# A change to a kernel

A Trainium2 kernel in raw Bass. Each change is traced through the code before it is run; then its result is given, and at the end why.

## The inputs

From the reference program:

~~~python
D_MODEL = 1024
BATCH = 1
SEQ = 256
DEPTH = 2
DEC_BATCH = 8
DEC_SEQ = 4
PAST_LEN = 2048
PAGE_SIZE = 128
D_MIX = D_MODEL
D_A = D_MIX // 4
D_B = D_MIX // 4
D_C = D_MIX // 4
D_D = D_MIX - D_A - D_B - D_C
CONV_A_W = 31
CONV_C_W = 3
CHUNK = 128
N_HEADS_B = 4
HD_B = D_B // N_HEADS_B
POOL_WINDOWS = (2, 4, 8, 16)
N_POOL_GROUPS = 4
POOL_GC = D_D // N_POOL_GROUPS
POOL_PAST = 15
D_IN = 2 * D_A + 2 * D_B + 3 * D_C + D_D
SPLIT_POINTS = (D_A, 2 * D_A, 2 * D_A + D_B, 2 * D_A + 2 * D_B, 2 * D_A + 2 * D_B + D_C,
                2 * D_A + 2 * D_B + 2 * D_C, 2 * D_A + 2 * D_B + 3 * D_C)
D_FF = (7 * D_MODEL) // 2
N_EXPERTS = 8
TOP_K = 2
MOE_BLOCK = 128
N_DENSE = (DEPTH + 1) // 2
N_MOE = DEPTH // 2
ALPHA = (2.0 * DEPTH) ** 0.25
BETA = (8.0 * DEPTH) ** -0.25
LN_EPS = 1e-5
kernel_name = "hymba_conv_gmlp_pool_deepnorm_decode"
~~~

The reference program's inputs, by name, type and shape:

~~~text
x_prompt: float32 [1, 256, 1024]
x_sample: float32 [8, 4, 1024]
state_conv_a: float32 [2, 8, 30, 256]
state_conv_c: float32 [2, 8, 2, 256]
state_pool_d: float32 [2, 8, 15, 256]
ln_in_g: float32 [1024]
ln_in_b: float32 [1024]
w_in: float32 [2, 1024, 2048]
conv_a_w: float32 [2, 31, 256]
conv_a_b: float32 [2, 256]
ln_a_g: float32 [2, 256]
ln_a_b: float32 [2, 256]
ln_v_g: float32 [2, 256]
ln_v_b: float32 [2, 256]
w_s: float32 [2, 4, 128, 128]
b_s: float32 [2, 4, 128]
conv_c_w: float32 [2, 3, 256]
w_pool: float32 [2, 4, 64, 64]
pool_scale: float32 [2, 256]
w_out: float32 [2, 1024, 1024]
ln_mix_g: float32 [2, 1024]
ln_mix_b: float32 [2, 1024]
w_ff_gate: float32 [1, 1024, 3584]
w_ff_up: float32 [1, 1024, 3584]
w_ff_down: float32 [1, 3584, 1024]
w_router: float32 [1, 1024, 8]
w_e_gate: float32 [1, 8, 1024, 3584]
w_e_up: float32 [1, 8, 1024, 3584]
w_e_down: float32 [1, 8, 3584, 1024]
ln_ffn_g: float32 [2, 1024]
ln_ffn_b: float32 [2, 1024]
~~~

## The kernel

This version passes the check below. Parts that the changes do not touch are left out, as marked.

~~~python
from contextlib import ExitStack
import numpy as np
import concourse.bass as bass
from concourse import mybir
ALU = mybir.AluOpType
ACT = mybir.ActivationFunctionType
AX_X = mybir.AxisListType.X
F32 = mybir.dt.float32
F32R = mybir.dt.float32r
I32 = mybir.dt.int32
P = 128
DEPTH, D_MODEL, SEQ, DEC_BATCH, DEC_SEQ = 2, 1024, 256, 8, 4
N_SAMPLE = DEC_BATCH * DEC_SEQ
TOKENS = SEQ + N_SAMPLE
KB = D_MODEL // P
MB = 2
TAPS_A, TAPS_C, POOL_PAST = 31, 3, 15
PAST_A, PAST_C = TAPS_A - 1, TAPS_C - 1
HEADS, CHUNK = 4, 128
D_FF, N_EXPERTS = 3584, 8
FB = D_FF // P
ALPHA = (2.0 * DEPTH) ** 0.25
LN_EPS = 1e-5
TT = 3
TILE_ROWS = [P, P, TOKENS - 2 * P]
# ... lines 26 to 30 left out
GC = 512
# ... lines 32 to 35 left out
W = 128
MAX_EXTRA = 2 * TOKENS // (W + 1)
LEVELS = (TOKENS - 1) // W
CAND = LEVELS * N_EXPERTS
N_ITEMS = N_EXPERTS + MAX_EXTRA + 1
LEN_A = PAST_A + SEQ + DEC_BATCH * (PAST_A + DEC_SEQ)
LEN_C = PAST_C + SEQ + DEC_BATCH * (PAST_C + DEC_SEQ)
# ... lines 43 to 55 left out
LNS = ["in", "v0", "a0", "mix0", "ffn0", "v1", "a1", "mix1", "ffn1"]
LN_BLOCKS = {n: (MB if n[0] in "va" else KB) for n in LNS}
LN_AT = {n: sum(LN_BLOCKS[m] for m in LNS[:i]) for i, n in enumerate(LNS)}
def vec_at(name, layer=None):
    if layer is None:
        return {"ln_in_g": 0, "ln_in_b": KB}[name]
    at = 2 * KB + layer * VEC_LAYER
# ... lines 63 to 68 left out
    at = 0
# ... lines 70 to 74 left out
def build(nc, t_in, t_out):
    ctx = ExitStack()
    with ctx:
        def sb(name, shape, dt=F32):
            return ctx.enter_context(nc.sbuf_tensor(name, shape, dt))
        def sem(name):
            return ctx.enter_context(nc.semaphore(name))
# ... lines 82 to 84 left out
        x_hi = sb("x_hi", [P, KB, TOKENS], F32R)
        x_lo = sb("x_lo", [P, KB, TOKENS], F32R)
# ... lines 87 to 89 left out
        a_lo = ad_lo[:, 0:GB * W].rearrange("p (f n) -> p f n", f=GB)
        h = sb("h", [P, KB, TOKENS])
        r = sb("r", [P, KB, TOKENS])
        ybuf = sb("ybuf", [P, KB * TOKENS])
# ... lines 94 to 100 stand in the diff
        ones_mix = sb("ones_mix", [P, P])
        ones_model = sb("ones_model", [P, P])
        ws_t = sb("ws_t", [P, DEPTH, HEADS, CHUNK])
        ws_s = sb("ws_s", [N_SAMPLE, DEPTH, HEADS, N_SAMPLE])
        bs = sb("bs", [P, DEPTH, MB, TOKENS])
        w_pool = sb("w_pool", [P, DEPTH, MB, P])
        w_router = sb("w_router", [P, KB, N_EXPERTS])
# ... lines 108 to 111 left out
        table = sb("table", [1, 1 + MAX_EXTRA], I32)
        bank = [ctx.enter_context(nc.psum_tensor(f"bank{i}", [P, 512], F32)) for i in range(8)]
        def part(buf, at, *dims):
            n = int(np.prod(dims))
            v = buf[:, at:at + n]
            if len(dims) == 2:
                v = v.rearrange("p (a b) -> p a b", a=dims[0])
            if len(dims) == 3:
                v = v.rearrange("p (a b c) -> p a b c", a=dims[0], b=dims[1])
            return v, at + n
        at = 0
        acc_a, at = part(work, at, MB, TOKENS)
        sig, at = part(work, at, MB, TOKENS)
        gv, at = part(work, at, MB, TOKENS)
        vn, at = part(work, at, MB, TOKENS)
        gu, at = part(work, at, MB, TOKENS)
        cc, at = part(work, at, MB, TOKENS)
        sq_s, at = part(work, at, MB, TOKENS)
        acc_c, at = part(work, at, MB, LEN_C)
        sum_a, at = part(work, at, MB, LEN_D)
        sum_b, at = part(work, at, MB, LEN_D)
        v_tok, at = part(work, at, TT, MB * P)
# ... lines 134 to 137 left out
        diag_l, _ = part(ybuf, 0, TT, P)
        diag_s = sq_s.rearrange("p b t -> p (b t)")[:, 0:TT * P].rearrange("p (t n) -> p t n", t=TT)
        n_prod = DEC_BATCH * DEC_SEQ * TAPS_A
        prod_s = [ybuf[:, b * n_prod:(b + 1) * n_prod].rearrange("p (s l t) -> p s l t", s=DEC_BATCH, l=DEC_SEQ)
                  for b in range(MB)]
# ... lines 143 to 158 stand in the diff
        chosen, at = part(ybuf, at, TT, N_EXPERTS)
        cand_pos, at = part(ybuf, at, TT, CAND)
        cand_gate, at = part(ybuf, at, TT, CAND)
        col, at = part(ybuf, at, 8, TT)
        counts, at = part(ybuf, at, N_EXPERTS)
        is_extra, at = part(ybuf, at, CAND)
        extra_rank, at = part(ybuf, at, CAND)
        picked, at = part(ybuf, at, MAX_EXTRA, CAND)
        tmp, at = part(ybuf, at, max(MAX_EXTRA, CAND) * CAND)
        tab_f, at = part(ybuf, at, 1 + MAX_EXTRA)
        assert at <= KB * TOKENS
        def const(name, dims=None):
            a, n = cst_at(name)
            v = cst[:, a:a + n]
            return v.rearrange("p (a b) -> p a b", a=dims) if dims else v
        ident = const("ident")
        before = const("before")
# ... lines 176 to 181 left out
        ln_mean, ln_xc, ln_sq, ln_var = sem("ln_mean"), sem("ln_xc"), sem("ln_sq"), sem("ln_var")
        ln_ve, ln_rs, ln_xn, ln_out = sem("ln_ve"), sem("ln_rs"), sem("ln_xn"), sem("ln_out")
        ln_spread = sem("ln_spread")
        z_ready, z_act, z_dve = sem("z_ready"), sem("z_act"), sem("z_dve")
        conv_a, conv_c = sem("conv_a"), sem("conv_c")
        v_turned, v_tok_act = sem("v_turned"), sem("v_tok_act")
        mixed_b, b_sum, y_b = sem("mixed_b"), sem("b_sum"), sem("y_b")
        pool_step, mapped_d, y_d = sem("pool_step"), sem("mapped_d"), sem("y_d")
        proj_ready, r_ready = sem("proj_ready"), sem("r_ready")
        gate_ready, up_ready, silu_done, act_done = (sem("gate_ready"), sem("up_ready"),
# ... lines 192 to 199 stand in the diff
        chunk_done = sem("chunk_done")
        act_hi_done, act_lo_done = sem("act_hi_done"), sem("act_lo_done")
        in_hi_done, in_lo_done = sem("in_hi_done"), sem("in_lo_done")
        prods, summed_s = sem("prods"), sem("summed_s")
        hi_done, lo_done = sem("hi_done"), sem("lo_done")
        sel_ready, sel_w_ready, gathered = sem("sel_ready"), sem("sel_w_ready"), sem("gathered")
        x_hi_done, x_lo_done = sem("x_hi_done"), sem("x_lo_done")
        sel_turned, scat_ready = sem("sel_turned"), sem("scat_ready")
        e_silu, e_act, a_turned = sem("e_silu"), sem("e_act"), sem("a_turned")
        a_hi_done, a_lo_done = sem("a_hi_done"), sem("a_lo_done")
        y_lo_done, y_hi_done, scattered, added = (sem("y_lo_done"), sem("y_hi_done"), sem("scattered"),
                                            sem("added"))
# ... lines 212 to 223 left out
        for layer in range(DEPTH):
# ... lines 225 to 237 left out
        START = len(stream)
# ... lines 239 to 256 left out
        def before_split(p):
            return [(kind, g) for g in range(E_GROUPS) for kind, at in (
                ("silu", item_place["up", g, 1] + 2),
                ("act", item_place["up", g, 1] + 3),
                ("parts", item_place["gate", g + 1, 1] + 3 if g + 1 < E_GROUPS else CPI),
            ) if min(at, CPI) == p]
        SCATTER_BANKS = [2, 6, 7, 1, 4, 5, 3, 2]
        CUT_AHEAD = 2
# ... lines 265 to 270 stand in the diff
            xt = t_in["x_t"].rearrange("(k p) t -> p k t", p=P)
            for half in range(2):
                sp.dma_start(h[:, 4 * half:4 * half + 4, :], xt[:, 4 * half:4 * half + 4, :]).then_inc(x_in, 16)
            sp.dma_start(vec[:, :], t_in["vec"]).then_inc(vec_in, 16)
            sp.dma_start(cst[:, :], t_in["cst"]).then_inc(cst_in, 16)
            for c, (src, _, _) in enumerate(stream):
                if c >= SLOTS:
                    sp.wait_ge(lo_done, c - SLOTS + 1)
# ... lines 279 to 281 left out
            def load_item(i, expert):
                for p, (kind, g, half) in enumerate(item_chunks):
# ... lines 284 to 286 left out
                    if kind == "down":
                        rows = GC // 2
                        at = g * GC + half * rows
                        src = w[bass.ds(expert, 1), at:at + rows, :]
                        slot = down_of(c)
                    else:
                        rows = D_MODEL // 2
                        src = w[bass.ds(expert, 1), half * rows:(half + 1) * rows, g * GC:(g + 1) * GC]
                        slot = ring[c % SLOTS][:, :].rearrange("p (k n) -> p k n", n=GC)
                    src = src.rearrange("e (k p) n -> p (e k) n", p=P)
                    sp.dma_start(slot, src).then_inc(ring_in[c % SLOTS], 16)
            with sp.Fori(0, N_EXPERTS) as i:
                load_item(i, i)
            sp.wait_ge(table_ready, 1)
            n_items = sp.value_load(table[0:1, 0:1], min_val=N_EXPERTS, max_val=N_EXPERTS + MAX_EXTRA)
            with sp.If(n_items > N_EXPERTS):
                with sp.Fori(N_EXPERTS, n_items) as i:
                    expert = sp.value_load(table[0:1, bass.ds(i - (N_EXPERTS - 1), 1)],
# ... lines 305 to 314 stand in the diff
            def ln_sums(name, x, sq, weights, ready):
# ... lines 316 to 322 stand in the diff
                    pe.wait_ge(ln_sq, LN_AT[name] + b + 1)
                    last = mm(bank[7][:, 0:TOKENS], weights[:, :], sq[:, b, :], start=(b == 0), stop=(b == nb - 1))
                last.then_inc(ln_var, 1)
                yield
# ... lines 327 to 329 left out
                for t in range(TT):
                    rows = TILE_ROWS[t]
# ... lines 332 to 335 left out
            def large_ln(name, ready):
                for _ in ln_sums(name, r if name != "in" else h, sq_l, ones_model, ready):
                    pass
# ... lines 339 to 460 left out
            large_ln("in", lambda b: None)
            c = mixer(0, 0)
            large_ln("mix0", lambda b: pe.wait_ge(r_ready, b + 1))
            c = dense(c)
# ... lines 465 to 484 stand in the diff
                    mm(bank[1][:, t * 8:t * 8 + 8], (before if s == t else ones)[:, :], chosen[:, s, :],
                       start=(s == 0), stop=(s == t))
            for s in range(TT):
                last = mm(bank[1][:, 24:32], ones[:, :], chosen[:, s, :], start=(s == 0), stop=(s == TT - 1))
            last.then_inc(pos_ready, 1)
            def gather(n, half):
# ... lines 491 to 500 stand in the diff
                for n, (x, w) in enumerate(((hi, w_hi), (hi, w_lo), (lo, w_hi))):
# ... lines 502 to 515 stand in the diff
                        p = item_place[kind, g, half]
                        if kind == "gate" and g == 0:
                            pe.wait_ge(x_lo_done, i * 2 + half + 1)
# ... lines 519 to 525 stand in the diff
                    pe.wait_ge(e_act, i * E_GROUPS + g + 1)
                    for f in range(GB):
                        last = nc.tensor.transpose(bank[6][:, f * W:(f + 1) * W], gate_e[:, g % 2, f * P:(f + 1) * P],
# ... lines 529 to 543 left out
                hidden("gate", 0)
                pe.wait_ge(sel_w_ready, i + 1)
# ... lines 546 to 552 stand in the diff
                              start=(t == 0), stop=(t == TT - 1))
                last.then_inc(sel_turned, 1)
# ... lines 555 to 567 left out
                pe.wait_ge(x_lo_done, i * 2 + 3)
                for d in range(KB):
                    if d % 4 == 0:
                        pe.wait_ge(y_lo_done, i * 2 + d // 4 + 1)
                    if d == 6:
                        pe.wait_ge(x_lo_done, i * 2 + 4)
                    if d == 7:
                        pe.wait_ge(added, (i + 1) * KB + 1)
# ... lines 576 to 583 stand in the diff
            def v_at(name, layer, b):
                a = vec_at(name, layer) + b
                return vec[:, a:a + 1]
            def ln_squares(name, x, sq):
                for b in range(LN_BLOCKS[name]):
                    act.wait_ge(ln_xc, LN_AT[name] + b + 1)
                    A(sq[:, b, :], x[:, b, :], ACT.Square).then_inc(ln_sq, 1)
# ... lines 591 to 662 left out
            def large_ln(name, g, bias, cut_after=False):
                x = h if name == "in" else r
                ln_squares(name, x, sq_l)
                if name == "in":
                    cut(0)
                    cut(1)
                for b in range(KB):
                    act.wait_ge(ln_xn, LN_AT[name] + b + 1)
                    A(h[:, b, :], x[:, b, :], ACT.Identity, scale=vec[:, g + b:g + b + 1],
                      bias=vec[:, bias + b:bias + b + 1]).then_inc(ln_out, 1)
                    if cut_after and b:
                        act.wait_ge(ln_out, LN_AT[name] + b)
                        cut_rows(h, [b - 1])
                if cut_after:
                    act.wait_ge(ln_out, LN_AT[name] + KB)
                    cut_rows(h, [KB - 1])
# ... lines 679 to 696 left out
            for g in range(GROUPS):
                for f in range(FPC * g, FPC * (g + 1)):
# ... lines 699 to 701 left out
                    A(ad_hi[:, f % 2 * TOKENS:(f % 2 + 1) * TOKENS], act_d[:, f, :], ACT.Copy).then_inc(act_hi_done, 1)
                if g:
                    cut(DOWN_AT + g + 2)
            cut(DOWN_AT + GROUPS + 2)
            large_ln("ffn0", vec_at("ln_ffn_g", 0), vec_at("ln_ffn_b", 0), True)
# ... lines 707 to 727 stand in the diff
                            act.wait_ge(chunk_done, i * CPI + SPLIT + item_place["gate", g, 1] + 1)
                            if g >= 2:
                                act.wait_ge(a_turned, i * E_GROUPS + g - 1)
                            A(gate_e[:, g % 2, :], bank[2 * (g % 2)][:, :], ACT.Silu).then_inc(e_silu, 1)
                        if kind == "parts":
                            act.wait_ge(a_turned, i * E_GROUPS + g + 1)
                            A(a_hi, bank[6][:, :].rearrange("p (f n) -> p f n", f=GB),
                              ACT.Copy).then_inc(a_hi_done, 1)
                        if kind == "act" and g == 0:
                            act.wait_ge(sel_turned, i + 1)
                            A(scat[:, :], bank[7][:, 0:TOKENS], ACT.Copy)
                            A(slot_gate[:, :], bank[7][:, TOKENS:TOKENS + 1], ACT.Copy).then_inc(scat_ready, 1)
                    if CUT_AHEAD <= p < CPI:
                        item_arrived(act, i, p)
# ... lines 742 to 758 stand in the diff
            V = nc.vector
            def v_at(name, layer, b):
                a = vec_at(name, layer) + b
                return vec[:, a:a + 1]
# ... lines 763 to 769 stand in the diff
                    dve.wait_ge(lo_done, c)
                V.tensor_tensor(w_lo[c % SPLIT][:, :], ring[c % SLOTS][:, :], w_hi[c % SPLIT][:, :].bitcast(F32),
                                ALU.subtract).then_inc(lo_done, 1)
            def cut_one(x, stage, j, k):
                dve.wait_ge(in_hi_done, in_cuts(stage) + j + 1)
                V.tensor_tensor(x_lo[:, k, :], x[:, k, :], x_hi[:, k, :].bitcast(F32),
                                ALU.subtract).then_inc(in_lo_done, 1)
# ... lines 777 to 779 left out
            def ln_variance(name):
# ... lines 781 to 783 left out
                for t in range(TT):
                    rows = TILE_ROWS[t]
# ... lines 786 to 801 left out
            def mixer(layer, c0):
# ... lines 803 to 840 left out
                for tap in range(TAPS_A):
                    if tap in between:
                        between[tap]()
                    for b in range(MB):
                        w = v_at("conv_a_w", layer, tap * MB + b)
                        src, out = ext_a[:, b, tap:tap + SEQ], acc_a[:, b, 0:SEQ]
# ... lines 847 to 867 left out
                for b in range(MB):
# ... lines 869 to 872 left out
                    rows = acc_c[:, b, SEQ + PAST_C:LEN_C].rearrange("p (s l) -> p s l", s=DEC_BATCH)[:, :, 0:DEC_SEQ]
# ... lines 874 to 942 left out
            def step(ins):
                steps[0] += 1
                ins.then_inc(route, 1)
                dve.wait_ge(route, steps[0])
# ... lines 947 to 958 stand in the diff
                V.tensor_reduce(best, values, AX_X, ALU.max).then_inc(chosen_top, 1)
                tops[0] += 1
# ... lines 961 to 972 left out
            step(V.scalar_tensor_tensor(out=logit[:, :, :], in0=hot1[:, :, :], scalar=-3.0e38, in1=logit[:, :, :],
                                        op0=ALU.mult, op1=ALU.add))
            top(logit[:, :, :], hot2[:, :, :], col[:, 1, :])
# ... lines 976 to 985 stand in the diff
            item_p = item_pos[:, :, 0:N_EXPERTS]
            step(V.scalar_tensor_tensor(out=item_p, in0=bank[1][:, 0:24].rearrange("p (t e) -> p t e", t=TT),
                                        scalar=1.0, in1=chosen[:, :, :], op0=ALU.add, op1=ALU.mult))
            step(V.tensor_scalar(item_p, item_p, -1.0, None, ALU.add))
            def select(dst, column, ready):
                for t in range(TT):
                    rows = TILE_ROWS[t]
# ... lines 993 to 999 left out
            step(V.tensor_tensor(col[:, 5, :], col[:, 4, :], col[:, 2, :], ALU.mult))
            item_g = item_gate[:, :, 0:N_EXPERTS]
            step(V.tensor_tensor(item_g, hot1[:, :, :], over_experts(col[:, 4, :]), ALU.mult))
# ... lines 1003 to 1047 stand in the diff
                                           item_pos[0:rows, t, bass.ds(i, 1)], item_gate[0:rows, t, bass.ds(i, 1)],
                                           ALU.is_equal, ALU.mult)
                last.then_inc(sel_w_ready, 1)
                for p in range(CPI + 1):
                    for kind, g in before_split(p):
                        if kind == "act":
                            dve.wait_ge(e_silu, i * E_GROUPS + g + 1)
                            dve.wait_ge(chunk_done, i * CPI + SPLIT + item_place["up", g, 1] + 1)
                            V.tensor_tensor(gate_e[:, g % 2, :], gate_e[:, g % 2, :], bank[2 * (g % 2) + 1][:, :],
                                            ALU.mult).then_inc(e_act, 1)
                            if g == 3:
                                select(sel, bass.ds(i + 1, 1), sel_ready)
                        if kind == "parts":
                            dve.wait_ge(a_hi_done, i * E_GROUPS + g + 1)
                            V.tensor_tensor(a_lo, bank[6][:, :].rearrange("p (f n) -> p f n", f=GB),
                                            a_hi.bitcast(F32), ALU.subtract).then_inc(a_lo_done, 1)
                    if CUT_AHEAD <= p < CPI:
# ... lines 1065 to 1078 stand in the diff
                                           in0=bank[4 + half][:, :].rearrange("p (k n) -> p k n", k=4),
                                           scalar=slot_gate[:, 0:1],
# ... lines 1081 to 1090 stand in the diff
        @block.gpsimd
        def _(pool):
            G = nc.gpsimd
            def layer_norm_root(name):
                n = LNS.index(name)
                pool.wait_ge(ln_ve, n + 1)
                G.tensor_tensor(rstd_tok[:, :], var_tok[:, :], minus_half[:, :], ALU.pow).then_inc(ln_rs, 1)
            G.memset(w_pool[:, :, :, :], 0.0).then_inc(pool_set, 1)
# ... lines 1099 to 1128 left out
            def pooling(layer):
# ... lines 1130 to 1133 left out
                def add(dst, src, p0, b0, shift, lo):
# ... lines 1135 to 1174 left out
            for layer in range(DEPTH):
# ... lines 1176 to 1195 left out
                pool.wait_ge(ln_out, LN_AT[f"v{layer}"] + MB)
                for b in range(MB):
                    G.dma_start(t_out["v_p"][layer, b * P:(b + 1) * P], vn[:, b, SEQ - CHUNK:SEQ]).then_inc(st_v, 16)
                    G.dma_start(t_out["v_s"][layer, b * P:(b + 1) * P], vn[:, b, SEQ:TOKENS]).then_inc(st_v, 16)
                if layer + 1 < DEPTH:
                    pool.wait_ge(z_dve, 6 * layer + 6)
                    for s in (st_a, st_c, st_d):
# ... lines 1203 to 1208 stand in the diff
PARAMS = 3 * DEPTH + 1
_OUTS = {"y_t": (D_MODEL, TOKENS), "conv_a_p": (DEPTH, MB * P, PAST_A), "conv_a_s": (DEPTH, MB * P, DEC_BATCH, PAST_A),
         "conv_c_p": (DEPTH, MB * P, PAST_C), "conv_c_s": (DEPTH, MB * P, DEC_BATCH, PAST_C),
         "pool_d_p": (DEPTH, MB * P, POOL_PAST), "pool_d_s": (DEPTH, MB * P, DEC_BATCH, POOL_PAST),
         "v_p": (DEPTH, MB * P, CHUNK), "v_s": (DEPTH, MB * P, N_SAMPLE)}
def constants():
# ... lines 1215 to 1223 left out
    c["extra_no"] = np.tile(np.arange(MAX_EXTRA), (P, 1))
    c["earlier"] = np.tile(np.tril(np.ones((CAND, CAND)), -1).reshape(-1), (P, 1))
    c["cand_expert"] = np.tile(np.arange(CAND) % N_EXPERTS, (P, 1))
    return np.concatenate([c[n].reshape(P, size) for n, size in CST], axis=1).astype(np.float32)
def kernel(**inputs):
# ... lines 1229 to 1232 left out
    rows = np.concatenate([x["x_prompt"].reshape(SEQ, D_MODEL), x["x_sample"].reshape(N_SAMPLE, D_MODEL)])
    arrays["x_t"] = rows.T
    vecs = [x["ln_in_g"].reshape(-1, P), x["ln_in_b"].reshape(-1, P)]
    for layer in range(DEPTH):
        vecs += [x[name][layer].reshape(-1, P) for name, _ in VEC]
    arrays["vec"] = np.concatenate(vecs).T
    for name, src in (("past_a", "state_conv_a"), ("past_c", "state_conv_c"), ("past_d", "state_pool_d")):
# ... lines 1240 to 1262 left out
    return tuple(np.ascontiguousarray(o) for o in out)
~~~

## The check

Each version is built for the chip and then run in the instruction-level simulator with its race detector on. The run must end, and the outputs must be finite and agree with the reference within bounds. A version can fail by a data race, a semaphore race, a deadlock, NaN or inf, wrong values, a read of memory that it has not written, or a refusal by the build. The simulator fills memory that was never written with NaN and refuses most reads of bytes that still belong to an earlier tile.

## Change 1, to the kernel above

~~~diff
--- before.py
+++ after.py
@@ -94,7 +94,9 @@
         ext_a = sb("ext_a", [P, MB, LEN_A])
         ext_c = sb("ext_c", [P, MB, LEN_C])
         ext_d = sb("ext_d", [P, MB, LEN_D])
+        work_at = (nc.sbuf_base + 31) // 32 * 32
         work = sb("work", [P, FB * TOKENS])
+        assert nc.sbuf_base == work_at + 4 * FB * TOKENS
         vec = sb("vec", [P, VEC_ALL])
         cst = sb("cst", [P, CST_ALL])
         ones = sb("ones", [P, P])
@@ -143,16 +145,28 @@
         act_d = work[:, :].rearrange("p (f t) -> p f t", f=FB)
         gate_d, _ = part(ybuf, 0, 2, TOKENS)
         at = 0
-        h_tok, at = part(work, at, TT, D_MODEL)
         gate_e, at = part(work, at, 2, GC)
-        sel, at = part(work, at, TT, W)
         sel_w, at = part(work, at, TT, W)
+        def over_work(name, shape):
+            nonlocal at
+            t = nc.alloc_sbuf_tensor_at(name, shape, F32R, offset=work_at + 4 * at)
+            at += int(np.prod(shape[1:]))
+            assert at <= FB * TOKENS
+            return t
+        h_tok_hi = over_work("h_tok_hi", [P, TT, D_MODEL])
+        h_tok_lo = over_work("h_tok_lo", [P, TT, D_MODEL])
+        sel = over_work("sel", [P, TT, W])
         at = 0
-        y_hi, y_lo = x_hi[:, :, W:2 * W], x_lo[:, :, W:2 * W]
+        def slots_of(x, n):
+            flat = x[:, :, :].rearrange("p k t -> p (k t)")
+            return flat[:, n * KB * W:(n + 1) * KB * W].rearrange("p (k n) -> p k n", k=KB)
+        xs_hi, xs_lo = slots_of(x_hi, 0), slots_of(x_lo, 0)
+        y_hi, y_lo = slots_of(x_hi, 1), slots_of(x_lo, 1)
         slot_gate, at = part(ybuf, at, 1)
         item_pos, at = part(ybuf, at, TT, N_ITEMS)
         item_gate, at = part(ybuf, at, TT, N_ITEMS)
         logit, at = part(ybuf, at, TT, N_EXPERTS)
+        logit_t, at = part(ybuf, at, TOKENS)
         key, at = part(ybuf, at, TT, N_EXPERTS)
         hot1, at = part(ybuf, at, TT, N_EXPERTS)
         hot2, at = part(ybuf, at, TT, N_EXPERTS)
@@ -192,8 +206,9 @@
                                                      sem("silu_done"), sem("act_done"))
         down_chunk = sem("down_chunk")
         st_a, st_c, st_d, st_v, st_y = sem("st_a"), sem("st_c"), sem("st_d"), sem("st_v"), sem("st_y")
-        logits_ready, h_turned, h_tok_dve, h_tok_act = (sem("logits_ready"), sem("h_turned"),
-                                                        sem("h_tok_dve"), sem("h_tok_act"))
+        logits_ready, logits_out, logits_turned = sem("logits_ready"), sem("logits_out"), sem("logits_turned")
+        h_turned, h_tok_hi_done, h_tok_lo_done = sem("h_turned"), sem("h_tok_hi_done"), sem("h_tok_lo_done")
+        pad_ready, r_start = sem("pad_ready"), sem("r_start")
         route, exp_done, chosen_ready, pos_ready = (sem("route"), sem("exp_done"),
                                                     sem("chosen_ready"), sem("pos_ready"))
         table_ready, chosen_top = sem("table_ready"), sem("chosen_top")
@@ -265,6 +280,8 @@
         def in_cuts(stage):
             return KB * ["in", "y0", "mix0", "ffn0", "y1"].index(stage)
         Y_ORDER = [6, 7, 4, 5, 2, 3, 0, 1]
+        MEAN_BANK = {n: 0 if n == "ffn1" else 6 for n in LNS}
+        TURNS = [(0, 0), (1, 0), (0, 1), (1, 1), (2, 0), (2, 1)]
         block = ctx.enter_context(nc.Block())
         @block.sync
         def _(sp):
@@ -305,10 +322,10 @@
                                            min_val=0, max_val=N_EXPERTS - 1)
                     load_item(i, expert)
             y_out = t_out["y_t"].rearrange("(k p) t -> p k t", p=P)
-            for half in range(2):
-                sp.wait_ge(ln_out, LN_AT["ffn1"] + 4 * (half + 1))
-                sp.dma_start(y_out[:, 4 * half:4 * half + 4, :], h[:, 4 * half:4 * half + 4, :]).then_inc(st_y, 16)
-            sp.wait_ge(st_y, 32)
+            for q in range(4):
+                sp.wait_ge(ln_out, LN_AT["ffn1"] + 2 * (q + 1))
+                sp.dma_start(y_out[:, 2 * q:2 * q + 2, :], h[:, 2 * q:2 * q + 2, :]).then_inc(st_y, 16)
+            sp.wait_ge(st_y, 64)
         @block.tensor
         def _(pe):
             mm = nc.tensor.matmul
@@ -316,7 +333,8 @@
                 n, nb = LNS.index(name), LN_BLOCKS[name]
                 for b in range(nb):
                     ready(b)
-                    last = mm(bank[6][:, 0:TOKENS], weights[:, :], x[:, b, :], start=(b == 0), stop=(b == nb - 1))
+                    last = mm(bank[MEAN_BANK[name]][:, 0:TOKENS], weights[:, :], x[:, b, :], start=(b == 0),
+                              stop=(b == nb - 1))
                 last.then_inc(ln_mean, 1)
                 yield
                 for b in range(nb):
@@ -465,20 +483,30 @@
             large_ln("ffn0", lambda b: pe.wait_ge(r_ready, KB + b + 1))
             c = mixer(1, c)
             large_ln("mix1", lambda b: pe.wait_ge(r_ready, 2 * KB + b + 1))
-            pe.wait_ge(ln_out, LN_AT["mix1"] + KB)
+            def turn_tokens(t, k):
+                rows = TILE_ROWS[t]
+                return nc.tensor.transpose(bank[2 + 2 * t + k // 4][0:rows, k % 4 * P:(k % 4 + 1) * P],
+                                           h[:, k, t * P:t * P + rows], ident)
+            for k in range(KB):
+                pe.wait_ge(ln_out, LN_AT["mix1"] + k + 1)
+                last = mm(bank[0][0:N_EXPERTS, 0:TOKENS], w_router[:, k, :], h[:, k, :], start=(k == 0),
+                          stop=(k == KB - 1))
+                if k == KB - 1:
+                    last.then_inc(logits_ready, 1)
+                for t in range(2):
+                    last = turn_tokens(t, k)
+                    if k % 4 == 3:
+                        last.then_inc(h_turned, 1)
+            for half in range(2):
+                for k in range(4 * half, 4 * half + 4):
+                    last = turn_tokens(2, k)
+                last.then_inc(h_turned, 1)
+            pe.wait_ge(logits_out, 1)
             for t in range(TT):
                 rows = TILE_ROWS[t]
-                for k in range(KB):
-                    last = mm(bank[0][0:rows, t * 8:t * 8 + 8], h[:, k, t * P:t * P + rows], w_router[:, k, :],
-                              start=(k == 0), stop=(k == KB - 1))
-            last.then_inc(logits_ready, 1)
-            for t in range(TT):
-                rows = TILE_ROWS[t]
-                for half in range(2):
-                    for k in range(4):
-                        last = nc.tensor.transpose(bank[2 + 2 * t + half][0:rows, k * P:(k + 1) * P],
-                                                   h[:, 4 * half + k, t * P:t * P + rows], ident)
-                    last.then_inc(h_turned, 1)
+                last = nc.tensor.transpose(bank[1][0:rows, 64 + t * 8:64 + t * 8 + 8], logit_t[0:8, t * P:t * P + rows],
+                                           ident[0:8, 0:8])
+            last.then_inc(logits_turned, 1)
             pe.wait_ge(chosen_ready, 1)
             for t in range(TT):
                 for s in range(t + 1):
@@ -491,10 +519,10 @@
                 pe.wait_ge(sel_ready, n + 1)
                 for k in range(4 * half, 4 * half + 4):
                     for t in range(TT):
-                        rows = TILE_ROWS[t]
-                        last = mm(bank[2 + half][:, k % 4 * W:(k % 4 + 1) * W],
-                                  h_tok[0:rows, t, k * P:(k + 1) * P], sel[0:rows, t, :],
-                                  start=(t == 0), stop=(t == TT - 1))
+                        for rows in (h_tok_hi, h_tok_lo):
+                            last = mm(bank[2 + half][:, k % 4 * W:(k % 4 + 1) * W],
+                                      rows[:, t, k * P:(k + 1) * P], sel[:, t, :],
+                                      start=(t == 0 and rows is h_tok_hi), stop=(t == TT - 1 and rows is h_tok_lo))
                 last.then_inc(gathered, 1)
             def parts(out, hi, lo, w_at, columns, first, last):
                 slot = w_at % SPLIT
@@ -502,14 +530,13 @@
                     ins = mm(out, x, w[slot][:, columns], start=(first and n == 0), stop=(last and n == 2),
                              skip_group_check=True)
                 return ins
-            pe.wait_ge(h_tok_dve, 3)
-            pe.wait_ge(h_tok_act, 3)
+            pe.wait_ge(pad_ready, 3)
+            pe.wait_ge(h_tok_lo_done, 6)
             gather(0, 0)
             gather(0, 1)
             pe.sem_inc(chunk_done, SPLIT)
-            pe.wait_ge(table_ready, 1)
-            n_items = pe.value_load(table[0:1, 0:1], min_val=N_EXPERTS, max_val=N_EXPERTS + MAX_EXTRA)
-            with pe.Fori(0, n_items) as i:
+            pe.sem_inc(added, KB)
+            def item(i):
                 def hidden(kind, g):
                     out = bank[2 * (g % 2) + (kind == "up")][:, 0:GC]
                     for half in range(2):
@@ -519,7 +546,7 @@
                         pe.wait_ge(lo_done, i * CPI + START + p + 1)
                         for k in range(KB // 2):
                             kk = half * (KB // 2) + k
-                            last = parts(out, x_hi[:, kk, 0:W], x_lo[:, kk, 0:W], START + p, slice(k * GC, (k + 1) * GC),
+                            last = parts(out, xs_hi[:, kk, :], xs_lo[:, kk, :], START + p, slice(k * GC, (k + 1) * GC),
                                          kk == 0, kk == KB - 1)
                         last.then_inc(chunk_done, 1)
                 def turn(g):
@@ -546,7 +573,8 @@
                 pe.wait_ge(added, i * KB + KB)
                 for t in range(TT):
                     rows = TILE_ROWS[t]
-                    nc.tensor.transpose(bank[7][:, t * P:t * P + rows], sel[0:rows, t, :], ident[0:rows, 0:rows])
+                    nc.tensor.transpose(bank[7][:, t * P:t * P + rows], sel[0:rows, t, :].bitcast(F32),
+                                        ident[0:rows, 0:rows])
                 for t in range(TT):
                     rows = TILE_ROWS[t]
                     last = mm(bank[7][:, TOKENS:TOKENS + 1], sel_w[0:rows, t, :], ones[0:rows, 0:1],
@@ -576,8 +604,13 @@
                     out = bank[SCATTER_BANKS[d]][:, 0:TOKENS]
                     mm(out, y_hi[:, d, :], scat[:, :], start=True, stop=False)
                     mm(out, y_lo[:, d, :], scat[:, :], start=False, stop=True).then_inc(scattered, 1)
-            pe.wait_ge(added, n_items * KB + KB)
-            large_ln("ffn1", lambda b: None)
+            with pe.Fori(0, N_EXPERTS - 1) as i:
+                item(i)
+            pe.wait_ge(table_ready, 1)
+            n_items = pe.value_load(table[0:1, 0:1], min_val=N_EXPERTS, max_val=N_EXPERTS + MAX_EXTRA)
+            with pe.Fori(N_EXPERTS - 1, n_items) as i:
+                item(i)
+            large_ln("ffn1", lambda b: pe.wait_ge(added, n_items * KB + b + 1))
         @block.scalar
         def _(act):
             A = nc.scalar.activation
@@ -707,21 +740,22 @@
             mixer(1, DOWN_AT + GROUPS)
             large_ln("mix1", vec_at("ln_mix_g", 1), vec_at("ln_mix_b", 1))
             act.wait_ge(st_v, 128)
-            for t in range(TT):
+            for n, (t, half) in enumerate(TURNS):
                 rows = TILE_ROWS[t]
-                act.wait_ge(h_turned, 2 * t + 2)
-                A(h_tok[0:rows, t, 512:1024], bank[3 + 2 * t][0:rows, :], ACT.Copy).then_inc(h_tok_act, 1)
+                if n == 4:
+                    act.wait_ge(pad_ready, 3)
+                act.wait_ge(h_turned, n + 1)
+                A(h_tok_hi[0:rows, t, half * 512:(half + 1) * 512], bank[2 + 2 * t + half][0:rows, :],
+                  ACT.Copy).then_inc(h_tok_hi_done, 1)
             act.wait_ge(route, 5)
             A(col[:, 2, :], col[:, 2, :], ACT.Exp).then_inc(exp_done, 1)
             def tokens_hi(n, half):
                 act.wait_ge(gathered, n * 2 + half + 1)
-                A(x_hi[:, 4 * half:4 * half + 4, 0:W], bank[2 + half][:, :].rearrange("p (k n) -> p k n", k=4),
+                A(xs_hi[:, 4 * half:4 * half + 4, :], bank[2 + half][:, :].rearrange("p (k n) -> p k n", k=4),
                   ACT.Copy).then_inc(x_hi_done, 1)
             tokens_hi(0, 0)
             tokens_hi(0, 1)
-            act.wait_ge(table_ready, 1)
-            n_items = act.value_load(table[0:1, 0:1], min_val=N_EXPERTS, max_val=N_EXPERTS + MAX_EXTRA)
-            with act.Fori(0, n_items) as i:
+            def item(i, n_items=None):
                 for p in range(CPI + 1):
                     for kind, g in before_split(p):
                         if kind == "silu":
@@ -742,17 +776,28 @@
                         act.wait_ge(chunk_done, i * CPI + p + 1)
                         A(w_hi[(START + p) % SPLIT][:, :], ring[(START + p) % SLOTS][:, :], ACT.Copy).then_inc(hi_done, 1)
                 tokens_hi(i + 1, 0)
-                with act.If(i < n_items - 1):
+                def cut_next():
                     for p in range(CUT_AHEAD):
                         item_arrived(act, i + 1, p)
                         act.wait_ge(chunk_done, i * CPI + CPI + p + 1)
                         A(w_hi[(START + p) % SPLIT][:, :], ring[(START + p) % SLOTS][:, :], ACT.Copy).then_inc(hi_done, 1)
+                if n_items is None:
+                    cut_next()
+                else:
+                    with act.If(i < n_items - 1):
+                        cut_next()
                 act.wait_ge(chunk_done, i * CPI + SPLIT + CPI)
                 act.wait_ge(scat_ready, i + 1)
                 for half in range(2):
                     A(y_hi[:, 4 * half:4 * half + 4, :], bank[4 + half][:, :].rearrange("p (k n) -> p k n", k=4),
                       ACT.Copy, scale=slot_gate[:, 0:1]).then_inc(y_hi_done, 1)
                 tokens_hi(i + 1, 1)
+            with act.Fori(0, N_EXPERTS - 1) as i:
+                item(i)
+            act.wait_ge(table_ready, 1)
+            n_items = act.value_load(table[0:1, 0:1], min_val=N_EXPERTS, max_val=N_EXPERTS + MAX_EXTRA)
+            with act.Fori(N_EXPERTS - 1, n_items) as i:
+                item(i, n_items)
             large_ln("ffn1", vec_at("ln_ffn_g", 1), vec_at("ln_ffn_b", 1))
         @block.vector
         def _(dve):
@@ -763,7 +808,8 @@
             def ln_centre(name, x):
                 dve.wait_ge(ln_mean, LNS.index(name) + 1)
                 for b in range(LN_BLOCKS[name]):
-                    V.tensor_tensor(x[:, b, :], x[:, b, :], bank[6][:, 0:TOKENS], ALU.subtract).then_inc(ln_xc, 1)
+                    V.tensor_tensor(x[:, b, :], x[:, b, :], bank[MEAN_BANK[name]][:, 0:TOKENS],
+                                    ALU.subtract).then_inc(ln_xc, 1)
             def cut(c):
                 dve.wait_ge(hi_done, c + 1)
                 if c:
@@ -947,12 +993,12 @@
             def over_experts(v):
                 return v.unsqueeze(2).broadcast_to([P, TT, N_EXPERTS])
             rank8 = const("rank8").unsqueeze(1).broadcast_to([P, TT, N_EXPERTS])
-            dve.wait_ge(ln_out, LN_AT["mix1"] + KB)
-            dve.wait_ge(st_v, 128)
             step(V.memset(logit[:, :, :], 0.0))
             dve.wait_ge(logits_ready, 1)
-            V.tensor_copy(logit[:, 0:2, :], bank[0][:, 0:16].rearrange("p (t e) -> p t e", t=2))
-            V.tensor_copy(logit[0:N_SAMPLE, 2, :], bank[0][0:N_SAMPLE, 16:24]).then_inc(route, 1)
+            V.tensor_copy(logit_t[0:N_EXPERTS, :], bank[0][0:N_EXPERTS, 0:TOKENS]).then_inc(logits_out, 1)
+            dve.wait_ge(logits_turned, 1)
+            V.tensor_copy(logit[:, 0:2, :], bank[1][:, 64:80].rearrange("p (t e) -> p t e", t=2))
+            V.tensor_copy(logit[0:N_SAMPLE, 2, :], bank[1][0:N_SAMPLE, 80:88]).then_inc(route, 1)
             steps[0] += 1
             dve.wait_ge(route, steps[0])
             def top(values, hot, best):
@@ -976,10 +1022,12 @@
             step(V.tensor_tensor(chosen[:, :, :], hot1[:, :, :], hot2[:, :, :], ALU.add))
             valid = over_experts(const("valid"))
             V.tensor_tensor(chosen[:, :, :], chosen[:, :, :], valid, ALU.mult).then_inc(chosen_ready, 1)
-            for t in range(TT):
-                dve.wait_ge(h_turned, 2 * t + 1)
-                rows = TILE_ROWS[t]
-                V.tensor_copy(h_tok[0:rows, t, 0:512], bank[2 + 2 * t][0:rows, :]).then_inc(h_tok_dve, 1)
+            dve.wait_ge(pad_ready, 3)
+            for n, (t, half) in enumerate(TURNS):
+                dve.wait_ge(h_tok_hi_done, n + 1)
+                rows, at = TILE_ROWS[t], slice(half * 512, (half + 1) * 512)
+                V.tensor_tensor(h_tok_lo[0:rows, t, at], bank[2 + 2 * t + half][0:rows, :],
+                                h_tok_hi[0:rows, t, at].bitcast(F32), ALU.subtract).then_inc(h_tok_lo_done, 1)
             step(V.tensor_tensor(col[:, 2, :], col[:, 1, :], col[:, 0, :], ALU.subtract))
             dve.wait_ge(pos_ready, 1)
             dve.wait_ge(chosen_ready, 1)
@@ -1003,45 +1051,56 @@
             step(V.tensor_tensor(hot2[:, :, :], hot2[:, :, :], over_experts(col[:, 5, :]), ALU.mult))
             step(V.tensor_tensor(item_g, item_g, hot2[:, :, :], ALU.add))
             step(V.tensor_copy(counts[:, :], bank[1][:, 24:32]))
-            for m in range(LEVELS):
-                a = m * N_EXPERTS
-                V.tensor_scalar(is_extra[:, a:a + N_EXPERTS], counts[:, :], float((m + 1) * W), None, ALU.is_gt)
-                V.tensor_scalar(cand_pos[:, :, a:a + N_EXPERTS], item_p, -float((m + 1) * W), None, ALU.add)
-                step(V.tensor_copy(cand_gate[:, :, a:a + N_EXPERTS], item_g))
-            square = tmp[:, 0:CAND * CAND].rearrange("p (a b) -> p a b", a=CAND)
-            step(V.tensor_tensor(square, const("earlier", CAND),
-                                 is_extra[:, :].unsqueeze(1).broadcast_to([P, CAND, CAND]), ALU.mult))
-            step(V.tensor_reduce(extra_rank[:, :], square, AX_X, ALU.add))
-            step(V.tensor_tensor(picked[:, :, :], extra_rank[:, :].unsqueeze(1).broadcast_to([P, MAX_EXTRA, CAND]),
-                                 const("extra_no").unsqueeze(2).broadcast_to([P, MAX_EXTRA, CAND]), ALU.is_equal))
-            step(V.tensor_tensor(picked[:, :, :], picked[:, :, :],
-                                 is_extra[:, :].unsqueeze(1).broadcast_to([P, MAX_EXTRA, CAND]), ALU.mult))
-            for src, dst in ((cand_pos, item_pos), (cand_gate, item_gate)):
-                for t in range(TT):
-                    prod = tmp[:, 0:MAX_EXTRA * CAND].rearrange("p (a b) -> p a b", a=MAX_EXTRA)
-                    step(V.tensor_tensor(prod, picked[:, :, :],
-                                         src[:, t, :].unsqueeze(1).broadcast_to([P, MAX_EXTRA, CAND]), ALU.mult))
-                    step(V.tensor_reduce(dst[:, t, N_EXPERTS:N_EXPERTS + MAX_EXTRA], prod, AX_X, ALU.add))
-                step(V.memset(dst[:, :, N_ITEMS - 1:N_ITEMS], 0.0))
-            prod = tmp[:, 0:MAX_EXTRA * CAND].rearrange("p (a b) -> p a b", a=MAX_EXTRA)
-            step(V.tensor_tensor(prod, picked[:, :, :],
-                                 const("cand_expert").unsqueeze(1).broadcast_to([P, MAX_EXTRA, CAND]), ALU.mult))
-            step(V.tensor_reduce(tab_f[:, 1:1 + MAX_EXTRA], prod, AX_X, ALU.add))
-            step(V.tensor_reduce(tab_f[:, 0:1], is_extra[:, :], AX_X, ALU.add))
-            step(V.tensor_scalar(tab_f[:, 0:1], tab_f[:, 0:1], float(N_EXPERTS), None, ALU.add))
-            V.tensor_copy(table[0:1, :], tab_f[0:1, :]).then_inc(table_ready, 1)
-            for d in range(KB):
-                V.tensor_scalar(r[:, d, :], h[:, d, :], ALPHA, None, ALU.mult).then_inc(added, 1)
-            dve.wait_ge(table_ready, 1)
-            dve.wait_ge(gathered, 1)
+            def extra_items():
+                for d in range(KB):
+                    V.tensor_scalar(r[:, d, :], h[:, d, :], ALPHA, None, ALU.mult).then_inc(r_start, 1)
+                    yield
+                for m in range(LEVELS):
+                    a = m * N_EXPERTS
+                    V.tensor_scalar(is_extra[:, a:a + N_EXPERTS], counts[:, :], float((m + 1) * W), None, ALU.is_gt)
+                    V.tensor_scalar(cand_pos[:, :, a:a + N_EXPERTS], item_p, -float((m + 1) * W), None, ALU.add)
+                    step(V.tensor_copy(cand_gate[:, :, a:a + N_EXPERTS], item_g))
+                    yield
+                square = tmp[:, 0:CAND * CAND].rearrange("p (a b) -> p a b", a=CAND)
+                step(V.tensor_tensor(square, const("earlier", CAND),
+                                     is_extra[:, :].unsqueeze(1).broadcast_to([P, CAND, CAND]), ALU.mult))
+                yield
+                step(V.tensor_reduce(extra_rank[:, :], square, AX_X, ALU.add))
+                yield
+                step(V.tensor_tensor(picked[:, :, :], extra_rank[:, :].unsqueeze(1).broadcast_to([P, MAX_EXTRA, CAND]),
+                                     const("extra_no").unsqueeze(2).broadcast_to([P, MAX_EXTRA, CAND]), ALU.is_equal))
+                yield
+                step(V.tensor_tensor(picked[:, :, :], picked[:, :, :],
+                                     is_extra[:, :].unsqueeze(1).broadcast_to([P, MAX_EXTRA, CAND]), ALU.mult))
+                yield
+                for src, dst in ((cand_pos, item_pos), (cand_gate, item_gate)):
+                    for t in range(TT):
+                        prod = tmp[:, 0:MAX_EXTRA * CAND].rearrange("p (a b) -> p a b", a=MAX_EXTRA)
+                        step(V.tensor_tensor(prod, picked[:, :, :],
+                                             src[:, t, :].unsqueeze(1).broadcast_to([P, MAX_EXTRA, CAND]), ALU.mult))
+                        yield
+                        step(V.tensor_reduce(dst[:, t, N_EXPERTS:N_EXPERTS + MAX_EXTRA], prod, AX_X, ALU.add))
+                        yield
+                    step(V.memset(dst[:, :, N_ITEMS - 1:N_ITEMS], 0.0))
+                    yield
+                prod = tmp[:, 0:MAX_EXTRA * CAND].rearrange("p (a b) -> p a b", a=MAX_EXTRA)
+                step(V.tensor_tensor(prod, picked[:, :, :],
+                                     const("cand_expert").unsqueeze(1).broadcast_to([P, MAX_EXTRA, CAND]), ALU.mult))
+                yield
+                step(V.tensor_reduce(tab_f[:, 1:1 + MAX_EXTRA], prod, AX_X, ALU.add))
+                yield
+                step(V.tensor_reduce(tab_f[:, 0:1], is_extra[:, :], AX_X, ALU.add))
+                yield
+                step(V.tensor_scalar(tab_f[:, 0:1], tab_f[:, 0:1], float(N_EXPERTS), None, ALU.add))
+                yield
+                V.tensor_copy(table[0:1, :], tab_f[0:1, :]).then_inc(table_ready, 1)
             def tokens_lo(n, half):
                 dve.wait_ge(x_hi_done, n * 2 + half + 1)
-                V.tensor_tensor(x_lo[:, 4 * half:4 * half + 4, 0:W], bank[2 + half][:, :].rearrange("p (k n) -> p k n", k=4),
-                                x_hi[:, 4 * half:4 * half + 4, 0:W].bitcast(F32), ALU.subtract).then_inc(x_lo_done, 1)
+                V.tensor_tensor(xs_lo[:, 4 * half:4 * half + 4, :], bank[2 + half][:, :].rearrange("p (k n) -> p k n", k=4),
+                                xs_hi[:, 4 * half:4 * half + 4, :].bitcast(F32), ALU.subtract).then_inc(x_lo_done, 1)
             tokens_lo(0, 0)
             tokens_lo(0, 1)
-            n_items = dve.value_load(table[0:1, 0:1], min_val=N_EXPERTS, max_val=N_EXPERTS + MAX_EXTRA)
-            with dve.Fori(0, n_items) as i:
+            def item(i, n_items=None, beside=iter(())):
                 for t in range(TT):
                     rows = TILE_ROWS[t]
                     last = V.tensor_scalar(sel_w[0:rows, t, :], const("slot")[0:rows, :],
@@ -1065,14 +1124,19 @@
                         dve.wait_ge(hi_done, i * CPI + START + p + 1)
                         V.tensor_tensor(w_lo[(START + p) % SPLIT][:, :], ring[(START + p) % SLOTS][:, :],
                                         w_hi[(START + p) % SPLIT][:, :].bitcast(F32), ALU.subtract).then_inc(lo_done, 1)
+                        next(beside, None)
+                        next(beside, None)
                 tokens_lo(i + 1, 0)
-                def cut_next(p):
-                    with dve.If(i < n_items - 1):
+                def cut_next():
+                    for p in range(CUT_AHEAD):
                         dve.wait_ge(hi_done, i * CPI + CPI + START + p + 1)
                         V.tensor_tensor(w_lo[(START + p) % SPLIT][:, :], ring[(START + p) % SLOTS][:, :],
                                         w_hi[(START + p) % SPLIT][:, :].bitcast(F32), ALU.subtract).then_inc(lo_done, 1)
-                cut_next(0)
-                cut_next(1)
+                if n_items is None:
+                    cut_next()
+                else:
+                    with dve.If(i < n_items - 1):
+                        cut_next()
                 for half in range(2):
                     dve.wait_ge(y_hi_done, i * 2 + half + 1)
                     V.scalar_tensor_tensor(out=y_lo[:, 4 * half:4 * half + 4, :],
@@ -1081,10 +1145,21 @@
                                            in1=y_hi[:, 4 * half:4 * half + 4, :].bitcast(F32), op0=ALU.mult,
                                            op1=ALU.subtract).then_inc(y_lo_done, 1)
                 tokens_lo(i + 1, 1)
+                dve.wait_ge(r_start, KB)
                 for d in range(KB):
                     dve.wait_ge(scattered, i * KB + d + 1)
                     V.tensor_tensor(r[:, d, :], r[:, d, :], bank[SCATTER_BANKS[d]][:, 0:TOKENS],
                                     ALU.add).then_inc(added, 1)
+            beside = extra_items()
+            item(0, beside=beside)
+            for _ in beside:
+                pass
+            with dve.Fori(1, N_EXPERTS - 1) as i:
+                item(i)
+            dve.wait_ge(table_ready, 1)
+            n_items = dve.value_load(table[0:1, 0:1], min_val=N_EXPERTS, max_val=N_EXPERTS + MAX_EXTRA)
+            with dve.Fori(N_EXPERTS - 1, n_items) as i:
+                item(i, n_items)
             ln_centre("ffn1", r)
             ln_variance("ffn1")
             ln_scale("ffn1", r)
@@ -1203,6 +1278,11 @@
                         pool.wait_ge(s, 64 * (layer + 1))
                     load_past(layer + 1)
                 layer_norm_root(f"mix{layer}")
+                if layer + 1 == DEPTH:
+                    pool.wait_ge(st_v, 64 * DEPTH)
+                    pool.wait_ge(ln_xn, LN_AT["mix1"] + KB)
+                    for v in (h_tok_hi, h_tok_lo, sel):
+                        G.memset(v[:, 2, :].bitcast(F32), 0.0).then_inc(pad_ready, 1)
                 layer_norm_root(f"ffn{layer}")
             for s in (st_a, st_c, st_d, st_v):
                 pool.wait_ge(s, 64 * DEPTH)
~~~

### Trace

1. Hunks in order.
- `work_at` and an assert around `work`; no bytes added.
- `h_tok` becomes `h_tok_hi`/`h_tok_lo`; `sel` becomes F32R. All three are laid over `work`. `xs_*`, `y_*` become flat slices of `x_hi`/`x_lo`; `logit_t` is added in `ybuf`.
- Semaphores `logits_out`, `logits_turned`, `h_tok_hi_done`, `h_tok_lo_done`, `pad_ready`, `r_start` are added.
- `MEAN_BANK` (bank 0 for ffn1) and `TURNS` are added; the y store is in quarters.
- TensorE: router product as [8, 288] in bank 0, turned back through bank 1 columns 64:88; transposes per k into banks 2 to 7; gather over 128 rows in two parts; loop split at 7; `pe.sem_inc(added, KB)`.
- ScalarE: six `h_tok_hi` copies; loop split.
- VectorE: two start waits removed; `h_tok_lo`; `extra_items` generator run inside an unrolled item 0; `r_start`.
- GpSimd: three pad memsets.

2. Layout. FB*TOKENS = 28*288 = 8064 words = 32256 bytes, a multiple of 32, so the assert can hold. Offsets in words: `gate_e` 0:1024, `sel_w` 1024:1408, `h_tok_hi` 1408:4480, `h_tok_lo` 4480:7552, `sel` 7552:7936. 7936 <= 8064. `xs` takes 0:1024 and `y` 1024:2048 of 2304 words, disjoint. `ybuf` grows inside by 288. With N_ITEMS = 13 and CAND = 16: 1+39+39+24+288, four 24s (`key`, `hot1`, `hot2`, `chosen`), 48+48+24+8+16+16+64+256+5 = 972 <= 2304. Any hidden part would have to exceed 1300 words to break the assert.

3. Early start on VectorE. `dve.wait_ge(ln_out, ...)` and `dve.wait_ge(st_v, 128)` are gone before `V.memset(logit...)`. Does `logit` (words 79:103) or `logit_t` (103:391) still have a reader? `diag_l` is `ybuf` 0:384; the scaled rows that VectorE has already produced depend on the spread product. The next read of `h` on VectorE is `r = h*ALPHA`, after `logits_ready`, which TensorE raises only after `ln_out` reached LN_AT["mix1"]+8. ScalarE's reads of `r` are over by then too. Closed.

4. TensorE before LN mix1 ends. At k=0 it writes banks 0, 2 and 4 while VectorE may still scale block 1 from the bank of the spread reciprocal root. The lines naming that bank are left out; the printed products of LN mix1 use 6 and 7. Banks 6 and 7 are written only by t=2, after `ln_out` for k=7, so after every scaling. No printed line puts a reader of LN mix1 in banks 0 to 5.

5. `h_turned`. k=3: t=0 gives 1, t=1 gives 2. k=7: 3 and 4. Then t=2: 5 and 6. TURNS is (0,0),(1,0),(0,1),(1,1),(2,0),(2,1), the same order. ScalarE at `n + 1` reads bank 2+2t+half: 2, 4, 3, 5, 6, 7. While it reads 2 or 4, TensorE has moved to 3 and 5 or on; never the same bank. VectorE reads each bank after `h_tok_hi_done` n+1, when ScalarE has left it. The Trainium skill's page on PSUM asks for ordering by bank between any two engines; that holds.

6. Logits. The product has lhsT [128,8] and rhs [128,288], output [8,288] fp32, 1152 bytes, one bank. `logit_t[0:8]` is written before `logits_out`; the transposes read [8, rows] with an 8x8 identity into [rows, 8]. VectorE copies 64:80 for 128 rows and 80:88 for 32 rows; the remaining rows of `logit` were zeroed by the stepped memset. The bank 1 position products follow `chosen_ready`, raised after those copies. Does ScalarE's `route` 5 still fit? Memset 1, copy 2, masking 3, chosen 4, subtraction 5: unchanged.

7. Pads. The gather now reads rows 32:128 of t=2. GpSimd zeroes `h_tok_hi[:,2]`, `h_tok_lo[:,2]` and `sel[:,2]` after `st_v` 128 and `ln_xn` for mix1, so the `vn` stores and the mixer's uses of `work` are over. ScalarE waits `pad_ready` 3 at n=4; VectorE waits it before any `h_tok_lo`, and the first selection needs `item_pos`, which comes later. ScalarE's first four copies hit 1408:3456, the memset 3456:4480: disjoint. TensorE waits `pad_ready` 3 and `h_tok_lo_done` 6. Every byte is written. The memset goes through a float32 view of an F32R tensor; zero is exact, and whether a builder check objects to the producer's dtype is not stated by any page.

8. Gather sums. For each k: hi,t=0 starts, lo,t=2 stops, six products, groups one after another in the bank. Selection entries are 0 or 1, so hi + lo gives back the row closely.

9. `table_ready` removed before TensorE's items. Could `up` of group 0 write bank 1 while `counts` is read from 24:32? That read is stepped before `tokens_lo(0, 0)`, and the first `gate` waits `x_lo_done`. Ordered. Banks 4 to 7 were left by `h_tok_lo_done` 6.

10. `added`. TensorE adds 8 itself; its wait for i=0 is >= 8. VectorE's first increment needs `scattered` 1, which TensorE raises later, so no other increment can meet that wait. At d=7, item i: (i+1)*8+1 = 8+8i+1, reached by the first add. For ffn1: n_items*8+b+1 is reached by add b of the last item; at n_items=8 that runs 65 to 72, and the final count is 72. Closed without a semaphore race.

11. ffn1 mean in bank 0. SCATTER_BANKS holds 2,6,7,1,4,5,3,2: no 0. Bank 0's last reader is ScalarE's silu of g=6, well before the scatter. VectorE's remaining adds read other banks. The variance product in bank 7 follows `ln_sq`, hence all adds.

12. Generator. Yields: 8 + 2 + 4 + 14 + 4 = 32; the 33rd `next` emits the table copy. CPI is 28+14 = 42, so item 0 makes 2*(42-2) = 80 calls, all unrolled, and `step` counts stay exact. `item_pos` columns 8:13 are written there; item 0 reads columns 0 and 1, item 7 reads 8 much later. `dve.wait_ge(r_start, KB)` sits before the adds; the eight scalings were issued at p = 2 to 5. `item_p` and `item_g` columns 0:8 are only read.

13. Split loops. ScalarE and TensorE run 0:7 then 7:n_items; VectorE runs 0, then 1:7, then 7:n_items. For i <= 6 the unconditional `cut_next` matches i < n_items-1, since n_items >= 8. Experts up to 7 are loaded by sync without the table, and the table is finished in item 0, so no cycle forms. ScalarE's `h_tok_hi` copies precede its `route` 5 wait, and VectorE's wait for them needs no `exp_done`.

14. `sel` overwritten at g=3: `e_silu` of group 3 follows TensorE's gate 3, issued after the `sel` transposes; matmuls complete in program order per the Trainium skill's TensorE page. Output stores: four increments of 16, waited only at 64.

15. Weighing. No certain fault was met. The riskiest new access is TensorE's write of bank 1 in item 0 without `table_ready`; `pe.wait_ge(x_lo_done, i * 2 + half + 1)` closes it. Residual risks are the unseen spread bank and a builder objection to the float32 memset under F32R operands. The forecast is a pass.

Verdict before the run: it passes the check (chance of passing: 80 in 100).

### Result

The version passed the check. It also gave the right result on a Trainium2 chip.

## Why change 1 passed

A near version failed with a data race:

~~~text
PsumBankConflict: PSUM bank conflict (core 0): PE WRITE(bank6) and the earlier DVE READ(bank6) both use PSUM bank 6, partitions 0-31, and nothing orders them: the earlier instruction is DVE instruction #1152 and engine PE is only synchronized with DVE instructions through #1151.
Prior Instruction I-9618 : DVE TensorTensor wait:S[scattered]>=R[DVE_tmp_9615] out=[dt.float32@r_set+288:[[2304, 128], [1, 288]]] in=[dt.float32@r_set+288:[[2304, 128], [1, 288]], dt.float32@bank6_set:[[512, 128], [1, 288]]] op=AluOpType.add  update:S[added]++1
[cut]
~~~

From that version to this one:

~~~diff
--- before.py
+++ after.py
@@ -281,4 +281,5 @@
             return KB * ["in", "y0", "mix0", "ffn0", "y1"].index(stage)
         Y_ORDER = [6, 7, 4, 5, 2, 3, 0, 1]
+        MEAN_BANK = {n: 0 if n == "ffn1" else 6 for n in LNS}
         TURNS = [(0, 0), (1, 0), (0, 1), (1, 1), (2, 0), (2, 1)]
         block = ctx.enter_context(nc.Block())
@@ -333,5 +334,6 @@
                 for b in range(nb):
                     ready(b)
-                    last = mm(bank[6][:, 0:TOKENS], weights[:, :], x[:, b, :], start=(b == 0), stop=(b == nb - 1))
+                    last = mm(bank[MEAN_BANK[name]][:, 0:TOKENS], weights[:, :], x[:, b, :], start=(b == 0),
+                              stop=(b == nb - 1))
                 last.then_inc(ln_mean, 1)
                 yield
@@ -807,5 +809,6 @@
                 dve.wait_ge(ln_mean, LNS.index(name) + 1)
                 for b in range(LN_BLOCKS[name]):
-                    V.tensor_tensor(x[:, b, :], x[:, b, :], bank[6][:, 0:TOKENS], ALU.subtract).then_inc(ln_xc, 1)
+                    V.tensor_tensor(x[:, b, :], x[:, b, :], bank[MEAN_BANK[name]][:, 0:TOKENS],
+                                    ALU.subtract).then_inc(ln_xc, 1)
             def cut(c):
                 dve.wait_ge(hi_done, c + 1)
~~~

The most fragile place is the start of the last layer norm. The change replaces `pe.wait_ge(added, n_items * KB + KB)`, a wait for all eight adds, by `pe.wait_ge(added, n_items * KB + b + 1)`. After the first add TensorE may already write the mean sum. VectorE still has the adds d = 1 to 7 to do, and they read banks 6, 7, 1, 4, 5, 3, 2 of `SCATTER_BANKS`.

In the near version the mean went to bank 6, the bank of d = 1. The message shows this pair: a read of `bank6` with output `r_set+288`, which is `r[:, 1, :]`, by instruction #1152, while PE is synchronized only through #1151, the add of d = 0.

`MEAN_BANK = {n: 0 if n == "ffn1" else 6 for n in LNS}` puts the sum, and the read in `ln_centre`, in bank 0, which `SCATTER_BANKS` does not contain. Its last earlier reader is the silu of g = 6, ordered before TensorE through `e_silu` and `e_act`. The variance sum in bank 7 waits `ln_sq`, which follows VectorE's adds and centring. That two engines may not touch one bank's quadrant unordered comes from the message and from the Trainium skill's PSUM page.

The trace in hindsight. The forecast was right. Step 11 decided it, with step 10's count of 65 to 72: "SCATTER_BANKS holds 2,6,7,1,4,5,3,2: no 0". Step 15 nevertheless named bank 1 as the riskiest access.

Step 5 is false in "While it reads 2 or 4, TensorE has moved to 3 and 5 or on". At `h_turned` 1 ScalarE may read bank 2 while `turn_tokens(1, 3)` writes bank 4 and the router product writes bank 0. The banks still differ.

Steps 3, 4, 6 and 14 rested partly on left-out lines: the spread product and its bank, the steps inside `top`, and the call of gate 3, whose place after the printed `sel` transposes is not shown. The passing run settles step 4's bank and step 7's doubt about the float32 memset for the checker.

To carry over. When one wait for the end of a series of PSUM reads is split into a wait per block, check that the bank written after the first block is not one that the remaining reads still use.
